# A change to a kernel

A Trainium2 kernel in Tile for eight cores. Each change is traced through the code before it is run; then its result is given, and at the end why.

## The reference

~~~python
import math
import jax, jax.numpy as jnp
from jax import lax
import numpy as np
D_MODEL = 1024
BATCH = 1
SEQ = 256
DEPTH = 1
POOL_WIDTH = D_MODEL // 2
POOL_WINDOWS = (2, 4, 8, 16)
N_POOL_GROUPS = 4
POOL_GROUP = POOL_WIDTH // N_POOL_GROUPS
HEAD_DIM = 64
N_Q_HEADS = (D_MODEL // 2) // HEAD_DIM
N_KV_HEADS = N_Q_HEADS // 4
Q_PER_KV = N_Q_HEADS // N_KV_HEADS
ATTN_WIDTH = N_Q_HEADS * HEAD_DIM
KV_WIDTH = N_KV_HEADS * HEAD_DIM
WINDOW = 128
BLOCK = 128
N_BUCKETS = 32
MAX_DISTANCE = 128
N_EXPERTS = 32
TOP_K = 4
D_FF = D_MODEL
SWIGLU_LIMIT = 7.0
SWIGLU_ALPHA = 1.702
RMS_EPS = 1e-5
IN_WIDTH = POOL_WIDTH + ATTN_WIDTH + 2 * KV_WIDTH + 2 * D_MODEL
SPLITS = (POOL_WIDTH,
          POOL_WIDTH + ATTN_WIDTH,
          POOL_WIDTH + ATTN_WIDTH + KV_WIDTH,
          POOL_WIDTH + ATTN_WIDTH + 2 * KV_WIDTH,
          POOL_WIDTH + ATTN_WIDTH + 2 * KV_WIDTH + D_MODEL)
kernel_name = "hybrid_pool_swa_sink_moe"
def rmsnorm(x, g):
    xf = x.astype(jnp.float32)
    y = xf * lax.rsqrt(jnp.mean(xf * xf, axis=-1, keepdims=True) + RMS_EPS)
    return (y * g.astype(jnp.float32)).astype(x.dtype)
def t5_bucket(dist):
    max_exact = N_BUCKETS // 2
    d = np.maximum(dist, 1).astype(np.float32)
    large = max_exact + (np.log(d / max_exact) / math.log(MAX_DISTANCE / max_exact)
                         * (N_BUCKETS - max_exact)).astype(np.int32)
    large = np.minimum(large, N_BUCKETS - 1)
    return np.where(dist < max_exact, dist, large).astype(np.int32)
def multiscale_pool(u, pool_w, pool_scale):
    B, S, _ = u.shape
    ug = u.reshape(B, S, N_POOL_GROUPS, POOL_GROUP).astype(jnp.float32)
    cs = jnp.cumsum(ug, axis=1)
    cs0 = jnp.pad(cs, ((0, 0), (1, 0), (0, 0), (0, 0)))
    pos = jnp.arange(1, S + 1, dtype=jnp.float32)
    means = []
    for g, w in enumerate(POOL_WINDOWS):
        lo = jnp.pad(cs0[:, :S + 1 - w, g], ((0, 0), (w - 1, 0), (0, 0)))
        cnt = jnp.minimum(pos, float(w))[None, :, None]
        means.append((cs[:, :, g] - lo) / cnt)
    z = (jnp.stack(means, axis=2) - ug).astype(u.dtype)
    z = jnp.einsum('bsgc,gcd->bsgd', z, pool_w)
    return z.reshape(B, S, POOL_WIDTH) * pool_scale
def sliding_window_attention(q, k, v, sinks, rel_bias):
    B, S, _ = q.shape
    nb = S // BLOCK
    qb = q.reshape(B, nb, BLOCK, N_KV_HEADS, Q_PER_KV, HEAD_DIM)
    k4 = k.reshape(B, S, N_KV_HEADS, HEAD_DIM)
    v4 = v.reshape(B, S, N_KV_HEADS, HEAD_DIM)
    pad = ((0, 0), (BLOCK, 0), (0, 0), (0, 0))
    kp, vp = jnp.pad(k4, pad), jnp.pad(v4, pad)
    blk = (B, nb, BLOCK, N_KV_HEADS, HEAD_DIM)
    kb = jnp.concatenate([kp[:, :S].reshape(blk), k4.reshape(blk)], axis=2)
    vb = jnp.concatenate([vp[:, :S].reshape(blk), v4.reshape(blk)], axis=2)
    qi = np.arange(BLOCK)[:, None]
    kj = np.arange(2 * BLOCK)[None, :]
    dist = BLOCK + qi - kj
    in_band = (dist >= 0) & (dist < WINDOW)
    bucket = t5_bucket(np.clip(dist, 0, None))
    bias = jnp.transpose(rel_bias[bucket].astype(jnp.float32), (2, 0, 1))
    bias = bias.reshape(N_KV_HEADS, Q_PER_KV, BLOCK, 2 * BLOCK)
    kpos = (np.arange(nb)[:, None, None] - 1) * BLOCK + kj[None]
    mask = in_band[None] & (kpos >= 0)
    scores = jnp.einsum('bnqhgd,bnkhd->bnhgqk', qb, kb,
                        preferred_element_type=jnp.float32) * (HEAD_DIM ** -0.5)
    scores = jnp.where(mask[None, :, None, None], scores + bias[None, None], -1e30)
    sink = jnp.broadcast_to(sinks.astype(jnp.float32).reshape(1, 1, N_KV_HEADS, Q_PER_KV, 1, 1),
                            scores.shape[:-1] + (1,))
    probs = jax.nn.softmax(jnp.concatenate([scores, sink], axis=-1), axis=-1)[..., :-1]
    out = jnp.einsum('bnhgqk,bnkhd->bnqhgd', probs.astype(v.dtype), vb)
    return out.reshape(B, S, ATTN_WIDTH)
def clamped_swiglu(hu):
    glu, lin = hu[..., ::2], hu[..., 1::2]
    glu = jnp.minimum(glu, SWIGLU_LIMIT)
    lin = jnp.clip(lin, -SWIGLU_LIMIT, SWIGLU_LIMIT)
    return glu * jax.nn.sigmoid(SWIGLU_ALPHA * glu) * (lin + 1.0)
def moe(h, w_router, b_router, w_up, b_up, w_down, b_down):
    B, S, D = h.shape
    t = h.reshape(-1, D)
    logits = (t @ w_router + b_router).astype(jnp.float32)
    top_vals, top_idx = lax.top_k(logits, TOP_K)
    top_w = jax.nn.softmax(top_vals, axis=-1)
    gates = jnp.einsum('tk,tke->te', top_w, jax.nn.one_hot(top_idx, N_EXPERTS, dtype=jnp.float32))
    out = jnp.zeros((t.shape[0], D), jnp.float32)
    for e in range(N_EXPERTS):
        act = clamped_swiglu(t @ w_up[e] + b_up[e])
        out = out + gates[:, e:e + 1] * (act @ w_down[e] + b_down[e]).astype(jnp.float32)
    return out.astype(h.dtype).reshape(B, S, D)
def setup_float32(seed: int = 0) -> dict:
    key = jax.random.key(0)
    ks = jax.random.split(key, 20)
    f32 = jnp.float32
    n = lambda k, shape, s: jax.random.normal(k, shape, f32) * s
    return {
        "x": n(ks[0], (BATCH, SEQ, D_MODEL), 1.0),
        "norm1_g": 1.0 + n(ks[1], (DEPTH, D_MODEL), 0.02),
        "w_in": n(ks[2], (DEPTH, D_MODEL, IN_WIDTH), D_MODEL ** -0.5),
        "pool_w": n(ks[3], (DEPTH, N_POOL_GROUPS, POOL_GROUP, POOL_GROUP), POOL_GROUP ** -0.5),
        "pool_scale": 1.0 + n(ks[4], (DEPTH, POOL_WIDTH), 0.02),
        "w_pool_proj": n(ks[5], (DEPTH, POOL_WIDTH, D_MODEL), POOL_WIDTH ** -0.5),
        "sinks": n(ks[6], (DEPTH, N_Q_HEADS), 1.0),
        "w_attn_proj": n(ks[7], (DEPTH, ATTN_WIDTH, D_MODEL), ATTN_WIDTH ** -0.5),
        "w_out": n(ks[8], (DEPTH, D_MODEL, D_MODEL), D_MODEL ** -0.5),
        "norm2_g": 1.0 + n(ks[9], (DEPTH, D_MODEL), 0.02),
        "w_router": n(ks[10], (DEPTH, D_MODEL, N_EXPERTS), D_MODEL ** -0.5),
        "b_router": n(ks[11], (DEPTH, N_EXPERTS), 0.01),
        "w_up": n(ks[12], (DEPTH, N_EXPERTS, D_MODEL, 2 * D_FF), D_MODEL ** -0.5),
        "b_up": n(ks[13], (DEPTH, N_EXPERTS, 2 * D_FF), 0.01),
        "w_down": n(ks[14], (DEPTH, N_EXPERTS, D_FF, D_MODEL), D_FF ** -0.5),
        "b_down": n(ks[15], (DEPTH, N_EXPERTS, D_MODEL), 0.01),
        "rel_bias": n(ks[16], (N_BUCKETS, N_Q_HEADS), 0.5),
        "final_g": 1.0 + n(ks[17], (D_MODEL,), 0.02),
    }
def reference_float32(x, norm1_g, w_in, pool_w, pool_scale, w_pool_proj, sinks, w_attn_proj, w_out,
              norm2_g, w_router, b_router, w_up, b_up, w_down, b_down, rel_bias, final_g):
    for l in range(DEPTH):
        h = rmsnorm(x, norm1_g[l])
        u, q, k, v, g_pool, g_attn = jnp.split(h @ w_in[l], SPLITS, axis=-1)
        y_pool = multiscale_pool(u, pool_w[l], pool_scale[l]) @ w_pool_proj[l]
        y_attn = sliding_window_attention(q, k, v, sinks[l], rel_bias) @ w_attn_proj[l]
        mixed = jax.nn.sigmoid(g_pool) * y_pool + jax.nn.sigmoid(g_attn) * y_attn
        x = x + mixed @ w_out[l]
        x = x + moe(rmsnorm(x, norm2_g[l]), w_router[l], b_router[l], w_up[l], b_up[l],
                    w_down[l], b_down[l])
    return rmsnorm(x, final_g)
_drawn_inputs = setup_float32
def setup_float32(seed=0):
    import zlib
    import numpy as np
    out = dict(_drawn_inputs(seed))
    spreads = {}
    factors = {'sinks': 2.829, 'b_up': 8.0, 'b_down': 8.0, 'final_g': 2.871}
    for name, (base, spread) in spreads.items():
        noise = np.random.default_rng([zlib.crc32(name.encode()), seed]).standard_normal(out[name].shape)
        drawn = base * np.exp(spread * noise) if base else spread * noise
        out[name] = __import__('jax').numpy.asarray(drawn.astype(out[name].dtype))
    for name, factor in factors.items():
        out[name] = (out[name] * factor).astype(out[name].dtype)
    return out
def setup_inputs():
    return {k: jnp.asarray(v).astype(jnp.bfloat16) for k, v in setup_float32(0).items()}
def reference(**inputs):
    out = reference_float32(**{k: v.astype(jnp.float32) for k, v in inputs.items()})
    return jax.tree.map(lambda v: v.astype(jnp.bfloat16), out)
~~~

## The kernel

This version passes the check below. Lines that stand in the diff are not repeated here, as marked.

~~~python
import math
import numpy as np
import ml_dtypes
from concourse import mybir, bass
G8 = [list(range(8))]
C = ("core_a", "core_b", "hbm")
AF = mybir.ActivationFunctionType
OP = mybir.AluOpType
BF = mybir.dt.bfloat16
F32 = mybir.dt.float32
AX = mybir.AxisListType
def input_shard_spec():
    return {
        "w_up": (None, C, None, None),
        "w_down": (None, C, None, None),
        "b_up": (None, C, None),
        "b_down": (None, C, None),
        "w_attn_proj": (None, None, C),
        "w_pool_proj": (None, None, C),
        "w_out": (None, C, None),
    }
def t5_bucket(dist):
    d = np.maximum(dist, 1).astype(np.float32)
    large = 16 + (np.log(d / 16) / math.log(128 / 16) * 16).astype(np.int32)
# ... lines 25 to 36 stand in the diff
            onehot[t5_bucket(np.array([255 - i]))[0], i] = 1.0
        else:
            onehot[32, i] = 1.0
    band = np.zeros((4, 256, 256), np.float32)
    for g, w in enumerate((2, 4, 8, 16)):
        for s in range(256):
            lo = max(0, s - w + 1)
# ... lines 44 to 54 stand in the diff
    x = ins["x"][0]
    w_in = ins["w_in"][0]
    out = outs[0][0]
# ... lines 58 to 67 stand in the diff
    warm = st([128, 1], F32, "warm")
    nc.gpsimd.memset(warm[:], 0.0)
    nc.scalar.activation(warm[:], warm[:], AF.Exp)
# ... lines 71 to 78 stand in the diff
    nc.sync.dma_start(out=wA[:, :, 0:64], in_=wv[:, :, bass.ds(pid * 64 + 512, 64)])
# ... lines 80 to 87 stand in the diff
    nc.sync.dma_start(out=rb[:], in_=ins["rel_bias"][:, bass.ds(pid, 1)])
    BB = st([128, 386], BF, "BB")
    sk1 = st([128, 1], BF, "sk1")
# ... lines 91 to 103 stand in the diff
    wd_d = ins["w_down"][0]
    wu, wd = [], []
    stream = []
    def piece(out_, in_):
        d = nc.sync.dma_start(out=out_, in_=in_)
        if len(stream) >= 4:
            tc.add_manual_dep(d.ins, stream[-4].ins.name, mybir.DependencyInfo(mybir.DependencyClass.Sync, mybir.DependencyReason.DATA), reason="throttle")
        stream.append(d)
    def extra(n):
# ... lines 113 to 119 stand in the diff
            nc.sync.dma_start(out=pw[:], in_=ins["pool_w"][0].rearrange("g (p k) d -> (g p) k d", k=4))
        if n == 4:
            nc.sync.dma_start(out=wpp[:], in_=ins["w_pool_proj"][0].rearrange("(g d) f -> d g f", d=128))
        if n == 5:
# ... lines 124 to 136 stand in the diff
            for k in range(4):
# ... lines 138 to 147 stand in the diff
            if e < 3:
                for q in range(2):
                    piece(t[:, 2 * k + q, :], wdv[:, 2 * k + q, :])
# ... lines 151 to 170 stand in the diff
    bp = bank([128, 384])
    nc.tensor.matmul(bp[:], rbw[:], oh[:], start=True, stop=True)
    vrow = st([128, 384], BF, "vrow")
    nc.vector.tensor_copy(vrow[:], bp[:])
    nc.scalar.dma_start(out=skew[:, :], in_=vrow[:])
    sk = skew[:, :].flatten()[127 : 127 + 128 * 383].rearrange("(p w) -> p w", w=383)
    nc.scalar.dma_start(out=BB[:, 129:385], in_=sk[:, 0:256])
    nc.gpsimd.tensor_copy(BB[:, 128:129], sk1[:])
    nc.gpsimd.tensor_copy(BB[:, 385:386], sk1[:])
    nc.gpsimd.tensor_copy(BB[:, 0:128], BB[:, 257:385])
    ssq = st([128, 2], F32, "ssq")
# ... lines 182 to 187 stand in the diff
        nc.gpsimd.tensor_tensor(rs1[:, b : b + 1], rs1[:, b : b + 1], mhalf[:], OP.pow)
        nc.vector.tensor_scalar(xn[:, b, :], xs[:, b, :], rs1[:, b : b + 1], None, OP.mult)
# ... lines 190 to 196 stand in the diff
        for j in range(8):
            nc.tensor.matmul(qp[:, i, :], wA[:, j, i * 64 : i * 64 + 64], hT[:, j, :], start=(j == 0), stop=(j == 7))
    nc.vector.tensor_scalar(qk[:, 0, :], qp[:, 0, :], 0.125, None, OP.mult)
    nc.scalar.copy(qk[:, 1, :], qp[:, 1, :])
    vu = st([128, 2, 128], BF, "vu")
    vp = bank([128, 2, 128])
    for b in range(2):
        for j in range(8):
            nc.tensor.matmul(vp[:, b, :], hT[:, j, b * 128 : (b + 1) * 128], wA[:, j, 128:256], start=(j == 0), stop=(j == 7))
    nc.scalar.copy(vu[:], vp[:])
    sp = bank([128, 386])
    nc.tensor.matmul(sp[:], ident, BB[:], start=True, stop=False, skip_group_check=True)
    nc.tensor.matmul(sp[:, 0:128], qk[:, 0, 0:128], qk[:, 1, 0:128], start=False, stop=True, skip_group_check=True)
    nc.tensor.matmul(sp[:, 129:385], qk[:, 0, 128:256], qk[:, 1, :], start=False, stop=True, skip_group_check=True)
    nmx = st([128, 2], F32, "nmx")
    nc.vector.tensor_reduce(nmx[:, 0:1], sp[:, 0:129], AX.X, OP.max, negate=True)
    nc.vector.tensor_reduce(nmx[:, 1:2], sp[:, 129:386], AX.X, OP.max, negate=True)
    pe = st([128, 386], BF, "pe")
    den = st([128, 2], F32, "den")
    nc.scalar.activation(pe[:, 0:129], sp[:, 0:129], AF.Exp, bias=nmx[:, 0:1], accum_out=den[:, 0:1])
    nc.scalar.activation(pe[:, 129:386], sp[:, 129:386], AF.Exp, bias=nmx[:, 1:2], accum_out=den[:, 1:2])
    rden = st([128, 2], F32, "rden")
    nc.vector.reciprocal(rden[:], den[:])
    pn = st([128, 3, 128], BF, "pn")
    nc.vector.tensor_scalar(pn[:, 0, :], pe[:, 0:128], rden[:, 0:1], None, OP.mult)
    nc.vector.tensor_scalar(pn[:, 1:3, :].rearrange("p a b -> p (a b)"), pe[:, 129:385], rden[:, 1:2], None, OP.mult)
    tp = bank([128, 3, 128], BF)
    for i in range(3):
        nc.tensor.transpose(tp[:, i, :], pn[:, i, :], ident)
    pT = st([128, 3, 128], BF, "pT")
    nc.vector.tensor_copy(pT[:], tp[:])
    az = bank([128, 256])
    for b in range(2):
        nc.tensor.matmul(az[64:128, :], vu[:, b, 64:128], band[:, b, :], start=(b == 0), stop=(b == 1), skip_group_check=True)
    nc.tensor.matmul(az[0:64, 0:128], vu[:, 0, 0:64], pT[:, 0, :], start=True, stop=True, skip_group_check=True)
    nc.tensor.matmul(az[0:64, 128:256], vu[:, 0, 0:64], pT[:, 1, :], start=True, stop=False, skip_group_check=True)
    nc.tensor.matmul(az[0:64, 128:256], vu[:, 1, 0:64], pT[:, 2, :], start=False, stop=True, skip_group_check=True)
    azs = st([128, 256], BF, "azs")
    nc.vector.tensor_copy(azs[:], az[:])
    G1 = st([128, 8, 256], BF, "G1")
    def exchange(stream, dst, src, **kw):
        with tc.collective(replica_groups=G8, shared_outs=[dst], sems=1, stream=stream) as cc:
            (r,) = cc.sems
            inc = cc.remote_dma_broadcast_einops(dst, src, remote_sem=r, **kw)
            cc.wait_inc(r, inc, acquire=[dst])
    exchange("s0", G1[:], azs[:], repeat="R p f -> S p R f")
    th = st([128, 2, 256], F32, "th")
    gp = bank([128, 2, 256])
    for i in range(2):
        for j in range(8):
            nc.tensor.matmul(gp[:, i, :], wG[:, j, i * 128 : i * 128 + 128], hT[:, j, :], start=(j == 0), stop=(j == 7))
    nc.scalar.activation(th[:], gp[:], AF.Tanh, scale=0.5)
    tp = bank([128, 4, 128], BF)
    for k in range(4):
# ... lines 251 to 257 stand in the diff
        for k in range(4):
            c = 4 * h + k
            nc.tensor.matmul(mp[64:128, k, :], pwT[:, c * 16 : c * 16 + 16, :].rearrange("d p k -> d (p k)"), wpp[:, c // 2, :], start=True, stop=True)
        nc.scalar.copy(M[64:128, 4 * h : 4 * h + 4, :], mp[64:128])
    ya = bank([128, 256])
    yp = bank([128, 256])
    for c in range(8):
        nc.tensor.matmul(ya[:], wap[:, c, :], G1[0:64, c, :], start=(c == 0), stop=(c == 7))
        nc.tensor.matmul(yp[:], M[64:128, c, :], G1[64:128, c, :], start=(c == 0), stop=(c == 7))
    m1 = st([128, 256], F32, "m1")
    m2 = st([128, 256], F32, "m2")
    mx = st([128, 256], BF, "mx")
# ... lines 270 to 291 stand in the diff
            nc.tensor.matmul(acc[:], ident, dst[:, r, :], start=False, stop=(r == 7))
        return acc
    def norm_scale(acc, name):
        sq = st([128, 256], BF, name + "_sq")
# ... lines 296 to 302 stand in the diff
        return r
    R1 = st([128, 8, 256], BF, "R1")
    acc = reduce_scatter(wpart, R1, xo[:], ident)
    x2 = st([128, 256], F32, "x2")
# ... lines 307 to 317 stand in the diff
    for k in range(2):
        nc.tensor.transpose(tpf[:, k, :], h2[:, k * 128 : (k + 1) * 128], identf[:])
    h2T = st([128, 2, 128], F32, "h2T")
# ... lines 321 to 327 stand in the diff
    nc.vector.max(top[:], lg[:])
    ntop = st([32, 1], F32, "ntop")
    nc.vector.tensor_scalar(ntop[:], top[:, 0:1], -1.0, None, OP.mult)
    ex = st([32, 32], F32, "ex")
    nc.scalar.activation(ex[:], lg[:], AF.Exp, bias=ntop[:])
    gs = st([32, 32], F32, "gs")
    gsum = st([32, 1], F32, "gsum")
    nc.vector.scalar_tensor_tensor(gs[:], lg[:], top[:, 3:4], ex[:], OP.is_ge, OP.mult, accum_out=gsum[:])
    grc = st([32, 1], F32, "grc")
    nc.vector.reciprocal(grc[:], gsum[:])
# ... lines 338 to 344 stand in the diff
    for a in range(2):
        nc.tensor.matmul(pp[:, a, :], (strict if a == 0 else incl), m[:, 0, :], start=True, stop=False)
# ... lines 347 to 352 stand in the diff
    for e in range(4):
        for a in range(2):
            nc.vector.tensor_scalar(P[:, e, a, :], iota1[:, 0:64], pos[:, a, e : e + 1], None, OP.is_equal)
# ... lines 356 to 460 stand in the diff
~~~

## The check

Each version is built for the chip and then run in the instruction-level simulator with its race detector on. The run must end, and the outputs must be finite and agree with the reference within bounds. A version can fail by a data race, a semaphore race, a deadlock, NaN or inf, wrong values, a read of memory that it has not written, or a refusal by the build. The simulator fills memory that was never written with NaN and refuses most reads of bytes that still belong to an earlier tile. Tile gives a tile its slot at its first write; tiles of one tag take their slots in the order in which the code first writes them, while other ready work may be reordered; a deadlock over slots is found when the kernel is built.

## Change 1, to the kernel above

~~~diff
--- before.py
+++ after.py
@@ -25,12 +25,6 @@
     large = np.minimum(large, 31)
     return np.where(dist < 16, dist, large).astype(np.int32)
 def constants():
-    eye = np.eye(128, dtype=np.float32)
-    iota1 = np.tile(np.concatenate([np.arange(1, 65), np.arange(1, 65)]).astype(np.float32), (128, 1))
-    strict = np.triu(np.ones((128, 128), np.float32), 1)
-    incl = np.triu(np.ones((128, 128), np.float32), 0)
-    quad = np.kron(np.eye(32, dtype=np.float32), np.ones((4, 4), np.float32))
-    main = np.concatenate([eye, iota1, strict, incl, quad], 1)
     onehot = np.zeros((33, 384), np.float32)
     for i in range(384):
         if 128 <= i <= 255:
@@ -44,11 +38,10 @@
             band[g, lo : s + 1, s] = 1.0 / min(s + 1, w)
             band[g, s, s] -= 1.0
     b = ml_dtypes.bfloat16
-    return main.astype(b), onehot.astype(b), band.astype(b)
+    return onehot.astype(b), band.astype(b)
 def kernel(tc, ins, outs):
     nc = tc.nc
-    main_np, onehot_np, band_np = constants()
-    c_main = nc.inline_tensor(main_np, name="c_main")
+    onehot_np, band_np = constants()
     c_onehot = nc.inline_tensor(onehot_np, name="c_onehot")
     c_band = nc.inline_tensor(band_np, name="c_band")
     skew = nc.dram_tensor("skew_rows", [128, 384], BF)
@@ -58,10 +51,13 @@
     sb = tc.alloc_tile_pool(name="sb", bufs=1)
     wpool = tc.alloc_tile_pool(name="wp", bufs=8)
     wk = tc.alloc_tile_pool(name="wk", bufs=2)
-    ps = tc.alloc_tile_pool(name="ps", bufs=8, space=bass.MemoryType.PSUM)
+    ps = tc.alloc_tile_pool(name="ps", bufs=4, space=bass.MemoryType.PSUM)
+    tags = ["bk", "acc"]
     def bank(shape, dt=F32):
-        return ps.tile(shape, dt, name="bk", tag="bk")
-    share = {"xs": "b0", "O": "b0", "xn": "b1", "part": "b1", "R1": "b1", "hT": "b7", "bu": "b7", "wap": "b8", "bd": "b8", "G1": "b2", "R2": "b2", "wpart": "b3", "full": "b3", "wA": "b4", "Y": "b4", "wG": "b5", "t2": "b5", "th": "b6", "S": "b6"}
+        t = tags[0]
+        tags.append(tags.pop(0))
+        return ps.tile(shape, dt, name="bk", tag=t)
+    share = {"xs": "b0", "partA": "b0", "fin": "b0", "wpart": "b0", "xn": "b1", "R1": "b1", "fullA": "b1", "hT": "b7", "bu": "b7", "wap": "b8", "bd": "b8", "G1": "b2", "R2A": "b2", "wA": "b4", "Y": "b4", "wG": "b5", "t2": "b5", "th": "b6", "S": "b6", "wo": "b9", "R2B": "b9", "fullB": "b10", "M": "b10", "m1": "c1", "x3A": "c1", "m2": "c2", "partB": "c2", "qk": "c3", "h2": "c3", "pwT": "c4", "P": "c4", "pw": "c5", "h2T": "c5", "wpp": "c6", "wrf": "c6", "vrow": "c7", "pn": "c7", "pT": "c8", "oh": "c8", "grow": "c9", "PG": "c9"}
     def st(shape, dt, name):
         return sb.tile(shape, dt, name=name, tag=share.get(name, name))
     pid = nc.sync.partition_id()
@@ -71,8 +67,15 @@
     xs = st([128, 2, 1024], BF, "xs")
     for b in range(2):
         nc.sync.dma_start(out=xs[:, b, :], in_=x[b * 128 : (b + 1) * 128, :])
-    cm = st([128, 640], BF, "cm")
-    nc.scalar.dma_start(out=cm[:], in_=c_main[:, :])
+    ones = st([128, 128], BF, "ones")
+    nc.gpsimd.memset(ones[:], 1.0)
+    def mask(name, pattern, op, base, mul):
+        t = st([128, 128], BF, name)
+        nc.gpsimd.affine_select(t[:], ones[:], pattern, op, 0.0, base=base, channel_multiplier=mul)
+        return t[:]
+    mhalf = st([128, 1], F32, "mhalf")
+    nc.gpsimd.memset(mhalf[:], -0.5)
+    ident = mask("ident", [[-1, 128]], OP.is_equal, 0, 1)
     wA = st([128, 8, 256], BF, "wA")
     wG = st([128, 8, 256], BF, "wG")
     wv = w_in.rearrange("(j p) f -> p j f", p=128)
@@ -80,8 +83,9 @@
     nc.sync.dma_start(out=wA[:, :, 64:128], in_=wv[:, :, bass.ds((pid // 4) * 64 + 1024, 64)])
     nc.sync.dma_start(out=wA[:, :, 128:192], in_=wv[:, :, bass.ds((pid // 4) * 64 + 1152, 64)])
     nc.sync.dma_start(out=wA[:, :, 192:256], in_=wv[:, :, bass.ds(pid * 64, 64)])
-    g1 = st([128, 8], BF, "g1")
-    nc.scalar.dma_start(out=g1[:], in_=ins["norm1_g"][0].rearrange("(j p) -> p j", p=128))
+    rows = st([12, 128], BF, "rows")
+    nc.scalar.dma_start(out=rows[0:8, :], in_=ins["norm1_g"][0].rearrange("(j p) -> j p", p=128))
+    nc.scalar.dma_start(out=rows[8:12, :], in_=ins["pool_scale"][0].rearrange("(g d) -> g d", d=128))
     oh = st([33, 384], BF, "oh")
     nc.scalar.dma_start(out=oh[:], in_=c_onehot[:, :])
     rb = st([32, 1], BF, "rb")
@@ -91,13 +95,12 @@
     nc.sync.dma_start(out=sk1[:], in_=ins["sinks"][0, bass.ds(pid, 1)].partition_broadcast(128))
     band = st([128, 2, 256], BF, "band")
     pw = st([128, 4, 128], BF, "pw")
-    psc = st([128, 4], BF, "psc")
     wpp = st([128, 4, 128], BF, "wpp")
     wap = st([64, 8, 128], BF, "wap")
     wo = st([128, 1024], BF, "wo")
     xo = st([128, 256], BF, "xo")
-    g2 = st([128, 256], BF, "g2")
-    gf = st([128, 256], BF, "gf")
+    xo_view = x.rearrange("(a s q) f -> s a q f", a=2, s=8)
+    grow = st([4, 3, 256], BF, "grow")
     wr = st([128, 8, 32], BF, "wr")
     br = st([32, 32], BF, "br")
     wu_d = ins["w_up"][0]
@@ -113,7 +116,6 @@
         if n == 1:
             nc.sync.dma_start(out=wG[:, :, 0:128], in_=wv[:, :, bass.ds(pid * 128 + 1280, 128)])
             nc.sync.dma_start(out=band[:], in_=c_band[bass.ds(pid // 2, 1)].rearrange("o (b p) s -> p (o b) s", p=128))
-            nc.sync.dma_start(out=psc[:], in_=ins["pool_scale"][0].rearrange("(g d) -> d g", d=128))
         if n == 2:
             nc.sync.dma_start(out=wG[:, :, 128:256], in_=wv[:, :, bass.ds(pid * 128 + 2304, 128)])
         if n == 3:
@@ -124,13 +126,14 @@
             nc.sync.dma_start(out=wap[:], in_=ins["w_attn_proj"][0].rearrange("(c r) f -> r c f", r=64))
         if n == 6:
             nc.sync.dma_start(out=wo[:], in_=ins["w_out"][0])
-            nc.sync.dma_start(out=xo[:], in_=x.rearrange("t (c f) -> (t c) f", c=4)[bass.ds(pid * 128, 128), :])
+            for c in range(4):
+                nc.sync.dma_start(out=xo[c * 32 : c * 32 + 32, :], in_=xo_view[bass.ds(pid, 1), :, :, c * 256 : c * 256 + 256].rearrange("s a q f -> (s a) q f"))
             nc.sync.dma_start(out=wr[:], in_=ins["w_router"][0].rearrange("(j p) e -> p j e", p=128))
-            nc.sync.dma_start(out=g2[:], in_=ins["norm2_g"][0].rearrange("(o c f) -> o c f", o=1, c=4).broadcast_to([32, 4, 256]))
+            nc.sync.dma_start(out=grow[:, 0, :], in_=ins["norm2_g"][0].rearrange("(c f) -> c f", c=4))
+            nc.sync.dma_start(out=grow[:, 1, :], in_=ins["final_g"].rearrange("(c f) -> c f", c=4))
+            nc.sync.dma_start(out=grow[:, 2, 0:64], in_=ins["final_g"][768:1024].rearrange("(c f) -> c f", c=4))
             nc.sync.dma_start(out=br[:], in_=ins["b_router"][0].partition_broadcast(32))
-        if n == 7:
-            nc.sync.dma_start(out=gf[:], in_=ins["final_g"].rearrange("(o c f) -> o c f", o=1, c=4).broadcast_to([32, 4, 256]))
-    for e in range(4):
+    def load_up(e, after=lambda n: None):
         halves = []
         for h in range(2):
             t = wpool.tile([128, 4, 2048], BF, name="w", tag="w")
@@ -138,10 +141,10 @@
                 for q in range(2):
                     qs = slice(q * 1024, (q + 1) * 1024)
                     piece(t[:, k, qs], wu_d[e].rearrange("(j p) f -> p j f", p=128)[:, 4 * h + k, qs])
-                if e == 0:
-                    extra(4 * h + k + 1)
+                after(4 * h + k + 1)
             halves.append(t)
         wu.append(halves)
+    def load_down(e):
         t = wpool.tile([128, 8, 1024], BF, name="w", tag="w")
         wdv = wd_d[e].rearrange("(j p) f -> p j f", p=128)
         for k in range(4):
@@ -151,20 +154,33 @@
             else:
                 piece(t[:, :, k * 256 : (k + 1) * 256], wdv[:, :, k * 256 : (k + 1) * 256])
         wd.append(t)
-    ident = cm[:, 0:128]
-    iota1 = cm[:, 128:256]
-    strict = cm[:, 256:384]
-    incl = cm[:, 384:512]
-    quad = st([128, 128], F32, "quad")
-    nc.gpsimd.tensor_copy(quad[:], cm[:, 512:640])
+    load_up(0, extra)
+    load_up(1)
+    load_down(0)
+    load_up(2)
+    load_down(1)
+    load_up(3)
+    load_down(2)
+    load_down(3)
+    strict = mask("strict", [[1, 128]], OP.is_gt, 0, -1)
+    incl = mask("incl", [[1, 128]], OP.is_ge, 0, -1)
+    iota1t = st([128, 2, 64], BF, "iota1")
+    nc.gpsimd.iota(iota1t[:], [[0, 2], [1, 64]], base=1, channel_multiplier=0, allow_small_or_imprecise_dtypes=True)
+    iota1 = iota1t[:].rearrange("p a b -> p (a b)")
     identf = st([128, 128], F32, "identf")
-    nc.gpsimd.tensor_copy(identf[:], cm[:, 0:128])
-    mhalf = st([128, 1], F32, "mhalf")
-    nc.gpsimd.memset(mhalf[:], -0.5)
+    nc.gpsimd.tensor_copy(identf[:], ident)
+    quad = st([128, 4, 32], F32, "quad")
+    nc.gpsimd.tensor_add(quad[:, 0, :], identf[:, 0:32], identf[:, 32:64])
+    nc.gpsimd.tensor_add(quad[:, 1, :], identf[:, 64:96], identf[:, 96:128])
+    nc.gpsimd.tensor_add(quad[:, 0, :], quad[:, 0, :], quad[:, 1, :])
+    for c in range(1, 4):
+        nc.gpsimd.tensor_copy(quad[:, c, :], quad[:, 0, :])
     sel = st([4, 4, 128], BF, "sel")
-    nc.gpsimd.tensor_copy(sel[:], cm[0:4, 0:4].unsqueeze(2).to_broadcast([4, 4, 128]))
+    nc.gpsimd.tensor_copy(sel[:], ident[0:4, 0:4].unsqueeze(2).to_broadcast([4, 4, 128]))
     sel2 = st([4, 4, 128], BF, "sel2")
     nc.gpsimd.tensor_scalar(sel2[:], sel[:], 2.0, None, OP.mult)
+    blk = st([4, 4, 32], BF, "blk")
+    nc.gpsimd.tensor_copy(blk[:], sel[:, :, 0:32])
     rbw = st([33, 128], BF, "rbw")
     nc.gpsimd.memset(rbw[32:33, :], -1e30)
     nc.vector.tensor_copy(rbw[0:32, :], rb[:].to_broadcast([32, 128]))
@@ -182,6 +198,11 @@
     xn = st([128, 2, 1024], BF, "xn")
     rs1 = st([128, 2], F32, "rs1")
     hT = st([128, 8, 256], BF, "hT")
+    cols = st([128, 12], BF, "cols")
+    tp = bank([128, 12], BF)
+    nc.tensor.transpose(tp[:], rows[:], ident[0:12, 0:12])
+    nc.vector.tensor_copy(cols[:], tp[:])
+    g1, psc = cols[:, 0:8], cols[:, 8:12]
     for b in range(2):
         nc.scalar.activation(xn[:, b, :], xs[:, b, :], AF.Square, accum_out=ssq[:, b : b + 1])
         nc.vector.tensor_scalar(rs1[:, b : b + 1], ssq[:, b : b + 1], 1.0 / 1024, 1e-5, OP.mult, OP.add)
@@ -190,7 +211,7 @@
         tp = bank([128, 8, 128], BF)
         for j in range(8):
             nc.tensor.transpose(tp[:, j, :], xn[:, b, j * 128 : (j + 1) * 128], ident)
-        nc.vector.tensor_tensor(hT[:, :, b * 128 : (b + 1) * 128], tp[:], g1[:].unsqueeze(2).to_broadcast([128, 8, 128]), OP.mult)
+        nc.vector.tensor_tensor(hT[:, :, b * 128 : (b + 1) * 128], tp[:], g1.unsqueeze(2).to_broadcast([128, 8, 128]), OP.mult)
     qk = st([64, 2, 256], BF, "qk")
     qp = bank([64, 2, 256])
     for i in range(2):
@@ -251,7 +272,7 @@
         nc.tensor.transpose(tp[:, k, :], pw[:, k, :], ident)
     pwT = st([128, 128, 4], BF, "pwT")
     for k in range(4):
-        nc.vector.tensor_tensor(pwT[:, :, k].rearrange("d (g p) -> d g p", g=4), tp[:, k, :].rearrange("d (g p) -> d g p", g=4), psc[:].unsqueeze(2).to_broadcast([128, 4, 32]), OP.mult)
+        nc.vector.tensor_tensor(pwT[:, :, k].rearrange("d (g p) -> d g p", g=4), tp[:, k, :].rearrange("d (g p) -> d g p", g=4), psc.unsqueeze(2).to_broadcast([128, 4, 32]), OP.mult)
     M = st([128, 8, 128], BF, "M")
     for h in range(2):
         mp = bank([128, 4, 128])
@@ -270,22 +291,30 @@
     nc.vector.scalar_tensor_tensor(m1[:], th[:, 0, :], 1.0, yp[:], OP.add, OP.mult)
     nc.vector.scalar_tensor_tensor(m2[:], th[:, 1, :], 1.0, ya[:], OP.add, OP.mult)
     nc.vector.tensor_add(mx[:], m1[:], m2[:])
+    gains = st([128, 2, 256], F32, "gains")
+    gainB = st([128, 64], F32, "gainB")
+    gb_ = bank([128, 2, 256])
+    nc.tensor.matmul(gb_[:].rearrange("p a b -> p (a b)"), blk[:].rearrange("p a b -> p (a b)"), grow[:, 0:2, :].rearrange("p a b -> p (a b)"), start=True, stop=True)
+    nc.scalar.copy(gains[:], gb_[:])
+    gb_ = bank([128, 64])
+    nc.tensor.matmul(gb_[:], blk[:].rearrange("p a b -> p (a b)"), grow[:, 2, 0:64], start=True, stop=True)
+    nc.scalar.copy(gainB[:], gb_[:])
     bu = st([4, 2048], BF, "bu")
     bd = st([4, 1024], BF, "bd")
     nc.gpsimd.dma_start(out=bu[:], in_=ins["b_up"][0])
     nc.gpsimd.dma_start(out=bd[:], in_=ins["b_down"][0])
-    wpart = st([128, 2, 1024], BF, "wpart")
+    wpart = st([128, 4, 2, 256], BF, "wpart")
     for a in range(2):
         for n in range(2):
             pb = bank([128, 512])
-            nc.tensor.matmul(pb[:], mx[:, a::2], wo[:, n * 512 : (n + 1) * 512], start=True, stop=True)
+            nc.tensor.matmul(pb[:], mx[:, a * 128 : a * 128 + 128], wo[:, n * 512 : (n + 1) * 512], start=True, stop=True)
             if n == 0:
-                nc.vector.tensor_scalar(wpart[:, a, 0:512], pb[:], 0.5, None, OP.mult)
+                nc.vector.tensor_scalar(wpart[:, 0:2, a, :], pb[:].rearrange("p (c f) -> p c f", c=2), 0.5, None, OP.mult)
             else:
-                nc.scalar.mul(wpart[:, a, 512:1024], pb[:], 0.5)
-    RSP = "R (S q) a (c f) -> S (q a c) R f"
+                nc.scalar.mul(wpart[:, 2:4, a, :], pb[:].rearrange("p (c f) -> p c f", c=2), 0.5)
+    RSP = "R (S q) c a f -> S (c a q) R f"
     def reduce_scatter(src, dst, extra, extra_ident):
-        exchange("s1", dst[:], src[:], rearrange=RSP, sizes=dict(q=16, c=4))
+        exchange("s1", dst[:], src[:], rearrange=RSP, sizes=dict(q=16))
         acc = bank([128, 256])
         nc.tensor.matmul(acc[:], extra_ident, extra, start=True, stop=False)
         for r in range(8):
@@ -296,7 +325,7 @@
         s = st([128, 1], F32, name + "_s")
         nc.scalar.activation(sq[:], acc, AF.Square, accum_out=s[:])
         tot = bank([128, 1])
-        nc.tensor.matmul(tot[:], quad[:], s[:], start=True, stop=True)
+        nc.tensor.matmul(tot[:], quad[:].rearrange("p c f -> p (c f)"), s[:], start=True, stop=True)
         r = st([128, 1], F32, name + "_r")
         nc.vector.tensor_scalar(r[:], tot[:], 1.0 / 1024, 1e-5, OP.mult, OP.add)
         nc.gpsimd.tensor_tensor(r[:], r[:], mhalf[:], OP.pow)
@@ -307,11 +336,16 @@
     nc.vector.tensor_copy(x2[:], acc[:])
     r2 = norm_scale(acc[:], "n2")
     h2 = st([128, 256], F32, "h2")
-    nc.vector.scalar_tensor_tensor(h2[:], x2[:], r2[:], g2[:], OP.mult, OP.mult)
+    nc.vector.scalar_tensor_tensor(h2[:], x2[:], r2[:], gains[:, 0, :], OP.mult, OP.mult)
     h2b = st([128, 256], BF, "h2b")
     nc.vector.tensor_copy(h2b[:], h2[:])
-    t2 = st([128, 2, 1024], BF, "t2")
-    exchange("s2", t2[:], h2b[:], repeat="R (q a c) f -> S (R q) a (c f)", sizes=dict(a=2, c=4))
+    t2 = st([128, 4, 2, 256], BF, "t2")
+    exchange("s2", t2[:], h2b[:], repeat="R (c a q) f -> S (R q) c a f", sizes=dict(a=2, c=4))
+    x2B = st([128, 64], F32, "x2B")
+    xb = bank([128, 64])
+    for c in range(4):
+        nc.tensor.matmul(xb[c * 32 : c * 32 + 32, :], identf[96:128, 96:128], x2[96:128, c * 64 : c * 64 + 64], start=True, stop=True, skip_group_check=True, tile_position=(96, c * 32))
+    nc.vector.tensor_copy(x2B[:], xb[:])
     wrf = st([128, 8, 32], F32, "wrf")
     nc.gpsimd.tensor_copy(wrf[:], wr[:])
     tpf = bank([128, 2, 128])
@@ -321,7 +355,7 @@
     nc.vector.tensor_copy(h2T[:], tpf[:])
     lp = bank([32, 32])
     for j in range(8):
-        nc.tensor.matmul(lp[:], h2T[:, j % 2, (j // 2)::4], wrf[:, j, :], start=(j == 0), stop=(j == 7))
+        nc.tensor.matmul(lp[:], h2T[:, j % 2, (j // 2) * 32 : (j // 2) * 32 + 32], wrf[:, j, :], start=(j == 0), stop=(j == 7))
     lg = st([32, 32], F32, "lg")
     nc.vector.tensor_add(lg[:], lp[:], br[:])
     top = st([32, 8], F32, "top")
@@ -338,7 +372,7 @@
     gsb = st([32, 32], F32, "gsb")
     nc.vector.tensor_scalar(gsb[:], gs[:], grc[:], 0.5, OP.mult, OP.mult)
     gt = st([128, 2, 4], F32, "gt")
-    exchange("s3", gt[:], gsb[:], rearrange="R (q a) (S e) -> S (R q) a e", sizes=dict(a=2, e=4))
+    exchange("s3", gt[:], gsb[:], rearrange="R (a q) (S e) -> S (R q) a e", sizes=dict(a=2, e=4))
     m = st([128, 2, 4], BF, "m")
     nc.vector.tensor_scalar(m[:], gt[:], 0.0, None, OP.is_gt)
     pp = bank([128, 2, 4])
@@ -347,6 +381,11 @@
         nc.tensor.matmul(pp[:, a, :], strict, m[:, 1, :], start=False, stop=True)
     pos = st([128, 2, 4], F32, "pos")
     nc.vector.scalar_tensor_tensor(pos[:], pp[:], 1.0, m[:], OP.add, OP.mult)
+    cb = bank([1, 4])
+    for a in range(2):
+        nc.tensor.matmul(cb[:], ones[:, 0:1], m[:, a, :], start=(a == 0), stop=(a == 1))
+    most = st([1, 1], mybir.dt.int32, "most")
+    nc.vector.tensor_reduce(most[:], cb[:], AX.X, OP.max)
     P = st([128, 4, 2, 64], BF, "P")
     PG = st([128, 4, 2, 128], BF, "PG")
     S = st([128, 4, 2, 128], BF, "S")
@@ -356,105 +395,157 @@
     for e in range(4):
         for a in range(2):
             nc.vector.tensor_scalar(PG[:, e, a, :], iota1, pos[:, a, e : e + 1], gt[:, a, e : e + 1], OP.is_equal, OP.mult)
-    xgs = {}
-    def gather(e):
+    tags[:] = ["bk"]
+    acc4 = [[ps.tile([128, 4, 128], F32, name="acc", tag="acc") for _ in range(2)] for _ in range(2)]
+    ALL = slice(0, 4)
+    def gather(onehot):
         xg = wk.tile([128, 8, 64], BF, name="xg")
         gb = bank([128, 8, 64])
         for j in range(8):
             for a in range(2):
-                nc.tensor.matmul(gb[:, j, :], t2[:, a, j * 128 : (j + 1) * 128], P[:, e, a, :], start=(a == 0), stop=(a == 1))
+                nc.tensor.matmul(gb[:, j, :], t2[:, j // 2, a, j % 2 * 128 : j % 2 * 128 + 128], onehot[:, a, :], start=(a == 0), stop=(a == 1))
         nc.scalar.copy(xg[:], gb[:])
-        xgs[e] = xg
-    def up(e):
-        xg = xgs[e]
-        actT = wk.tile([128, 8, 64], BF, name="actT")
-        act = wk.tile([128, 2, 256], BF, name="act")
+        return xg
+    def up(e, xg, w, tag="act"):
+        act = wk.tile([128, 2, 256], BF, name="act", tag=tag)
         g = wk.tile([128, 2, 256], BF, name="g")
         t = wk.tile([128, 2, 256], BF, name="t")
         l = wk.tile([128, 2, 256], BF, name="l")
-        tps = bank([128, 4, 128], BF)
-        for k in range(2):
-            b_ = bank([128, 512])
+        bks = [bank([128, 512]) for _ in range(2)]
+        def mm(j, k):
             for h in range(2):
                 cs = slice((2 * k + h) * 512, (2 * k + h + 1) * 512)
-                nc.tensor.matmul(b_[64 * h : 64 * h + 64, :], sel[:, e, 0:64], bu[:, cs], start=True, stop=False, skip_group_check=True)
-            for j in range(8):
-                for h in range(2):
-                    cs = slice((2 * k + h) * 512, (2 * k + h + 1) * 512)
-                    nc.tensor.matmul(b_[64 * h : 64 * h + 64, :], xg[:, j, :], wu[e][j // 4][:, j % 4, cs], start=False, stop=(j == 7), skip_group_check=True)
+                o = bks[k][64 * h : 64 * h + 64, :]
+                if j < 0:
+                    nc.tensor.matmul(o, sel[:, e, 0:64], bu[:, cs], start=True, stop=False, skip_group_check=True)
+                else:
+                    nc.tensor.matmul(o, xg[:, j, :], w[j // 4][:, j % 4, cs], start=False, stop=(j == 7), skip_group_check=True)
+        for j in range(-1, 8):
+            for k in range(2):
+                mm(j, k)
+        for k in range(2):
+            b_ = bks[k]
             nc.vector.tensor_scalar(g[:, k, :], b_[:, 0::2], 7.0, None, OP.min)
             nc.scalar.activation(t[:, k, :], g[:, k, :], AF.Tanh, scale=0.851)
             nc.vector.tensor_scalar(l[:, k, :], b_[:, 1::2], 7.0, -7.0, OP.min, OP.max)
             nc.vector.scalar_tensor_tensor(l[:, k, :], l[:, k, :], 1.0, g[:, k, :], OP.add, OP.mult)
             nc.vector.scalar_tensor_tensor(act[:, k, :], t[:, k, :], 1.0, l[:, k, :], OP.add, OP.mult)
-        return act, tps, actT
-    def flip(act, tps, actT):
+        return act
+    def flip(act, tag="actT"):
+        actT = wk.tile([128, 8, 64], BF, name="actT", tag=tag)
+        tps = bank([128, 4, 128], BF)
         for k in range(2):
             for i in range(2):
                 nc.tensor.transpose(tps[:, 2 * k + i, :], act[:, k, i * 128 : (i + 1) * 128], ident)
-            nc.scalar.copy(actT[:, 4 * k : 4 * k + 4, :].rearrange("p (h i) s -> p i h s", h=2), tps[:, 2 * k : 2 * k + 2, :].rearrange("p i (h s) -> p i h s", h=2))
+        nc.scalar.copy(actT[:].rearrange("p (k h i) s -> p k i h s", k=2, h=2), tps[:].rearrange("p (k i) (h s) -> p k i h s", k=2, h=2))
         return actT
-    def down(e, act, qs):
+    def down(e, act, w, dst, qs):
         b_ = bank([128, 4, 128])
-        for h in range(2):
-            o = b_[64 * h : 64 * h + 64, qs, :]
-            cv = lambda ap: ap.rearrange("p (q h i) -> p q h i", q=4, h=2)[:, qs, h, :]
-            nc.tensor.matmul(o, sel2[:, e, 0:64], cv(bd[:, :]), start=True, stop=False, skip_group_check=True)
+        def mm(lhsT, r, **kw):
+            for h in range(2):
+                nc.tensor.matmul(b_[64 * h : 64 * h + 64, qs, :], lhsT, r.rearrange("p (q h i) -> p q h i", q=4, h=2)[:, qs, h, :], skip_group_check=True, **kw)
+        mm(sel2[:, e, 0:64], bd[:, :], start=True, stop=False)
         for j in range(8):
+            mm(act[:, j, :], w[:, j, :], start=False, stop=(j == 7))
+        nc.scalar.copy(dst[:, qs, :], b_[:, qs, :])
+    def scatter(s_, y, qs, start=False):
+        for a in range(2):
             for h in range(2):
-                o = b_[64 * h : 64 * h + 64, qs, :]
-                cv = lambda ap: ap.rearrange("p (q h i) -> p q h i", q=4, h=2)[:, qs, h, :]
-                nc.tensor.matmul(o, act[:, j, :], cv(wd[e][:, j, :]), start=False, stop=(j == 7), skip_group_check=True)
-        nc.scalar.copy(Y[:, e, qs, :], b_[:, qs, :])
+                nc.tensor.matmul(acc4[a][h][:, qs, :], s_[64 * h : 64 * h + 64, a, :], y[64 * h : 64 * h + 64, qs, :], start=start, stop=True, skip_group_check=True)
     Y = st([128, 4, 4, 128], BF, "Y")
-    O = st([128, 2, 1024], BF, "O")
-    part = st([128, 2, 1024], BF, "part")
-    def hview(t, a, h, qs):
-        return t[:, a, :].rearrange("p (q h i) -> p q h i", q=4, h=2)[:, qs, h, :]
-    def scatter(es, dst, qs, base=None):
+    def spread(dst, src):
+        tb = bank([128, 2, 128], BF)
         for a in range(2):
-            bks = [bank([128, 4, 128]) for _ in range(2)]
-            if base is not None:
-                for h in range(2):
-                    nc.tensor.matmul(bks[h][:, qs, :], ident, hview(base, a, h, qs), start=True, stop=False)
-            for i, e in enumerate(es):
-                for h in range(2):
-                    nc.tensor.matmul(bks[h][:, qs, :], S[64 * h : 64 * h + 64, e, a, :], Y[64 * h : 64 * h + 64, e, qs, :], start=(base is None and i == 0), stop=(i == len(es) - 1))
-            nc.vector.tensor_copy(hview(dst, a, 0, qs), bks[0][:, qs, :])
-            nc.scalar.copy(hview(dst, a, 1, qs), bks[1][:, qs, :])
-    ALL = slice(0, 4)
-    gather(0)
-    tb = bank([128, 4, 2, 128], BF)
-    for e in range(4):
-        act = up(e)
-        if e < 3:
-            gather(e + 1)
-        act = flip(*act)
+            nc.tensor.transpose(tb[:, a, :], src[:, a, :], ident)
+        nc.scalar.copy(dst, tb[:])
+    acts = [up(0, gather(P[:, 0]), wu[0])]
+    for e in range(3):
+        acts.append(up(e + 1, gather(P[:, e + 1]), wu[e + 1]))
         if e == 0:
             for ee in range(4):
+                spread(S[:, ee], PG[:, ee])
+        if e < 2:
+            down(e, flip(acts[e]), wd[e], Y[:, e], ALL)
+            scatter(S[:, e], Y[:, e], ALL, start=(e == 0))
+    ow = [wpool.tile([128, 4, 2048], BF, name="w", tag="w") for _ in range(2)]
+    od = wpool.tile([128, 8, 1024], BF, name="w", tag="w")
+    count = nc.values_load(most[0:1, 0:1], min_val=0, max_val=256)
+    with tc.If(count > 64):
+        for e in range(4):
+            for h in range(2):
+                nc.sync.dma_start(out=ow[h][:], in_=wu_d[e].rearrange("(j p) f -> p j f", p=128)[:, 4 * h : 4 * h + 4, :])
+            nc.sync.dma_start(out=od[:], in_=wd_d[e].rearrange("(j p) f -> p j f", p=128))
+            for r in range(1, 4):
+                pr = wk.tile([128, 2], F32, name="pr")
+                nc.vector.tensor_scalar(pr[:], pos[:, :, e], -64.0 * r, None, OP.add)
+                P2 = wk.tile([128, 2, 64], BF, name="P2")
+                PG2 = wk.tile([128, 2, 128], BF, name="PG2")
                 for a in range(2):
-                    nc.tensor.transpose(tb[:, ee, a, :], PG[:, ee, a, :], ident)
-            nc.scalar.copy(S[:], tb[:])
-        if e < 3:
-            down(e, act, ALL)
-        else:
-            scatter([0, 1, 2], O, ALL)
-            down(e, act, slice(0, 3))
-            scatter([3], part, slice(0, 3), base=O)
-            down(e, act, slice(3, 4))
-            scatter([3], part, slice(3, 4), base=O)
-    R2 = st([128, 8, 256], BF, "R2")
-    exchange("s4", R2[:], part[:], rearrange=RSP, sizes=dict(q=16, c=4))
-    acc = bank([128, 256])
-    for r in range(8):
-        nc.tensor.matmul(acc[:], ident, R2[:, r, :], start=(r == 0), stop=(r == 7))
-    x3 = st([128, 256], F32, "x3")
-    nc.vector.tensor_add(x3[:], acc[:], x2[:])
-    rf = norm_scale(x3[:], "nf")
-    of = st([128, 256], BF, "of")
-    nc.vector.scalar_tensor_tensor(of[:], x3[:], rf[:], gf[:], OP.mult, OP.mult)
-    full = st([128, 2, 1024], BF, "full")
-    exchange("s5", full[:], of[:], repeat="R (q a c) f -> S (R q) a (c f)", sizes=dict(a=2, c=4))
-    nc.sync.dma_start(out=out.rearrange("(p a) d -> p a d", a=2), in_=full[:])
+                    nc.vector.tensor_scalar(P2[:, a, :], iota1[:, 0:64], pr[:, a : a + 1], None, OP.is_equal)
+                    nc.vector.tensor_scalar(PG2[:, a, :], iota1, pr[:, a : a + 1], gt[:, a, e : e + 1], OP.is_equal, OP.mult)
+                S2 = wk.tile([128, 2, 128], BF, name="S2")
+                spread(S2[:], PG2)
+                a_ = flip(up(e, gather(P2), ow, "act2"), "actT2")
+                Y2 = wk.tile([128, 4, 128], BF, name="Y2")
+                down(e, a_, od, Y2, ALL)
+                scatter(S2, Y2, ALL)
+    a2 = flip(acts[2])
+    a3 = flip(acts[3])
+    down(2, a2, wd[2], Y[:, 2], ALL)
+    scatter(S[:, 2], Y[:, 2], ALL)
+    partA = st([128, 3, 2, 256], BF, "partA")
+    partB = st([128, 4, 2, 64], BF, "partB")
+    for q in range(4):
+        down(3, a3, wd[3], Y[:, 3], slice(q, q + 1))
+        scatter(S[:, 3], Y[:, 3], slice(q, q + 1))
+        for a in range(2):
+            for h in range(2):
+                if q == 3:
+                    dst, src = partB[:, 2 * h : 2 * h + 2, a, :], acc4[a][h][:, q, :].rearrange("p (c f) -> p c f", c=2)
+                else:
+                    dst, src = partA[:, q, a, h * 128 : h * 128 + 128], acc4[a][h][:, q, :]
+                (nc.scalar.copy if h else nc.vector.tensor_copy)(dst, src)
+    R2A = st([96, 8, 256], BF, "R2A")
+    R2B = st([128, 8, 64], BF, "R2B")
+    ofA = st([96, 256], BF, "ofA")
+    ofB = st([128, 66], BF, "ofB")
+    fullA = st([128, 3, 2, 256], BF, "fullA")
+    fullB = st([128, 4, 2, 66], BF, "fullB")
+    sA = st([128, 1], F32, "sA")
+    sB = st([128, 1], F32, "sB")
+    x3A = st([96, 256], F32, "x3A")
+    x3B = st([128, 64], F32, "x3B")
+    sqA = st([96, 256], BF, "sqA")
+    sqB = st([128, 64], BF, "sqB")
+    nc.gpsimd.memset(sA[:], 0.0)
+    exchange("s4", R2A[:], partA[:], rearrange=RSP, sizes=dict(q=16))
+    exchange("s6", R2B[:], partB[:], rearrange=RSP, sizes=dict(q=16))
+    tags[:] = ["bk"]
+    def total(n, src):
+        b_ = bank([n, src.shape[2]])
+        for r in range(8):
+            nc.tensor.matmul(b_[:], ident[0:n, 0:n], src[:, r, :], start=(r == 0), stop=(r == 7))
+        return b_
+    aA = total(96, R2A)
+    nc.vector.tensor_add(x3A[:], aA[:], x2[0:96, :])
+    nc.scalar.activation(sqA[:], x3A[:], AF.Square, accum_out=sA[0:96, :])
+    nc.vector.tensor_mul(ofA[:], x3A[:], gains[0:96, 1, :])
+    exchange("s5", fullA[:], ofA[:], repeat="R (c a q) f -> S (R q) c a f", sizes=dict(a=2, c=3))
+    aB = total(128, R2B)
+    nc.vector.tensor_add(x3B[:], aB[:], x2B[:])
+    nc.vector.tensor_mul(ofB[:, 0:64], x3B[:], gainB[:])
+    nc.scalar.activation(sqB[:], x3B[:], AF.Square, accum_out=sB[:])
+    nc.vector.tensor_add(ofB[:, 64:66].bitcast(F32), sA[:], sB[:])
+    exchange("s7", fullB[:], ofB[:], repeat="R (c a q) f -> S (R q) c a f", sizes=dict(a=2, c=4))
+    rf = st([128, 2], F32, "rf")
+    nc.vector.tensor_reduce(rf[:], fullB[:, :, :, 64:66].bitcast(F32).rearrange("p c a o -> p a (c o)"), AX.X, OP.add)
+    nc.vector.tensor_scalar(rf[:], rf[:], 1.0 / 1024, 1e-5, OP.mult, OP.add)
+    nc.gpsimd.tensor_tensor(rf[:], rf[:], mhalf[:].to_broadcast([128, 2]), OP.pow)
+    fin = st([128, 2, 1024], BF, "fin")
+    ov = out.rearrange("(a p) d -> p a d", a=2)
+    for a in range(2):
+        nc.vector.tensor_scalar(fin[:, a, 0:768].rearrange("p (c f) -> p c f", c=3), fullA[:, :, a, :], rf[:, a : a + 1], None, OP.mult)
+        nc.scalar.mul(fin[:, a, 768:1024].rearrange("p (c f) -> p c f", c=4), fullB[:, :, a, 0:64], rf[:, a : a + 1])
+        nc.sync.dma_start(out=ov[:, a, :], in_=fin[:, a, :])
     for p_ in (ps, wk, wpool, sb):
         p_.release()
~~~

### Trace

1. The diff, in order.
   - `constants`: drops `c_main`; the masks are now built on the chip.
   - Pools: `ps` becomes `bufs=4` under two tags, `bk` and `acc` (4 + 4 banks). `share` is rewritten.
   - `ones`, `ident`, `strict`, `incl`, `iota1`, `identf`, `quad`, `blk`: gpsimd builds.
   - `rows` → `cols`: one transpose replaces the `g1` and `psc` loads. `grow` → `gains`/`gainB`: matmuls replace the `g2` and `gf` loads.
   - Weight loads: order up0, up1, d0, up2, d1, up3, d2, d3 on 8 `w` slots.
   - Token layout: from (q a c) to (c a q), touching `xo`, `wpart`, `RSP`, `t2`, the router and `gt`.
   - `cb`/`most`, `tc.If(count > 64)`, `ow`, `od`: overflow path.
   - MoE: scatter accumulates in `acc4`. The tail is split into A (768 columns) and B (256 columns) on streams s4 to s7.

2. Masks. `ident` uses pattern -1, multiplier 1 and `is_equal`: p - j = 0, the identity. `strict` keeps j - p > 0 and `incl` keeps j - p >= 0, which are the two `triu` tables removed. The iota `[[0, 2], [1, 64]]`, base 1, gives 1..64 twice. `quad[:, 0, :]` sums four 32-column blocks of `identf`, so it is 1 where p % 32 = j, then is copied for c = 1..3. In the new layout p = c*32 + a*16 + q, so p % 32 names the token and the sum over c is right. These ops have SBUF operands only, as the Trainium skill's PSUM page demands of GpSimd. Closed.

3. `cols`: rows 0..7 hold `norm1_g`, rows 8..11 `pool_scale`; both DMAs write all 128 columns. The transpose with `ident[0:12, 0:12]` gives column j = `norm1_g[j*128+p]` and column 8+g = `pool_scale[g*128+d]`. Twelve bf16 columns is an even, contiguous count, so each element lands at its own address.

4. `gains`: does the matmul read unwritten parts of `grow`? It reads `grow[:, 0:2, :]` and `grow[:, 2, 0:64]`, exactly the three DMA targets. `blk[k, c, q]` is 1 where k = c, so partition c*32+aq gets row c. The first output is 512 fp32, one bank. `gainB` on partition c*32+aq is `final_g[768 + c*64 + f]`, the layout B needs.

5. Does the layout agree everywhere? Token = a*128 + S*16 + q.
   - `xo_view` "(a s q) f" with s = pid, filled at c*32: (c a q).
   - `wpart` uses `mx[:, a*128 : a*128+128]`, so partition = (S q); `RSP` sends it to (c a q).
   - `t2` lands on (R q) with axes c, a; `gather` takes `t2[:, j // 2, a, j % 2 * 128 ...]`: j = 0 gives c 0, first half; j = 5 gives c 2, second half; j = 7 gives c 3, second half.
   - Router: `h2T[:, j % 2, (j // 2) * 32 ...]` picks feature j*128 + p for 32 tokens (a q).
   - `gt` splits "(a q)" likewise, and `out` uses "(a p) d". All agree.

6. Shared single-slot tags, in write order: b0 xs, wpart, partA, fin; b1 xn, R1, fullA; b2 G1, R2A; b9 wo, R2B; b10 M, fullB; c2 m2, partB; c8 oh, pT; c9 grow, PG. Each predecessor's last read precedes its successor's first write in the code: `wo` ends at the `wpart` matmuls, `M` at `yp`, `grow` at `gainB`, `oh` at `bp`, `hT` (b7, then `bu`) at `gp`. No tile waits on one behind it in its own tag. The exchanges name their destinations in `shared_outs`, as s0 to s3 do.

7. Space is tight, so in bytes per partition, padded to 32. Shared tags: six of 4096, five of 2048, six of 1024, two of 768 = 42496. Unshared `sb` tiles (largest `gains` 2048; `sel`, `sel2`, `band`, `x2` 1024 each; two at 800): 17792. `wk`: eight tags of 1024, plus P2 256, PG2 512, S2 512, Y2 1024, pr 32 = 10528, times 2 = 21056. `wp`: 8 × 16384 = 131072. Total 212416. The Trainium skill's SBUF page leaves about 208 KiB after the scratch, in practice about 212,800. It fits by about 400 bytes.

8. `w` slots: up0, up1, d0, up2, d1 are 2+2+1+2+1 = 8. up3 waits for up0's release, d2 and d3 for up1's. Compute runs up(0), up(1), down(0), up(2), down(1), up(3), so each wait is on earlier work. At the `If` only wd[2] and wd[3] are live; `ow` and `od` need three of six free slots. `act`, 2 slots: act 2 needs flip(acts[0]), act 3 needs flip(acts[1]); both are traced earlier. The overflow path uses `act2`/`actT2`, so it does not queue behind acts[2] and acts[3]. No cycle.

9. PSUM. After `tags[:] = ["bk"]` the four `acc4` tiles hold all `acc` slots; every earlier `acc` tile is read out before. `up` takes two `bk` banks, `gather`, `down`, `flip` one each. Could scatter's h = 0 and h = 1, different row tiles, hit one bank? They write `acc4[a][0]` and `acc4[a][1]`, different banks. e = 0 uses `start=True` over the whole bank, so later `start=False` writes accumulate; expert 3's single-q slices find their bits set. `down`'s two starts lie on partitions 0-63 and 64-127, different quadrants.

10. `xb`: four fp32 matmuls from row tile 96 into column tiles 0, 32, 64, 96 of one bank. The TensorE page's positions include 96; the row tile is the same in all four, and each start clears its own quadrant. Partition c*32+aq receives `x2[96+aq, c*64+f]`, matching `gainB` and `partB`.

11. Overflow. `cb` counts tokens per expert; `most` is their maximum. `pr = pos - 64r` against 1..64 for r = 1..3 covers ranks 65..256. If the branch is skipped, `ow` and `od` are read nowhere else.

12. Tail. For q = 0..2 `partA[:, q, a, h*128...]` is filled for both h; q = 3 fills `partB[:, 2h:2h+2]`. R2A has 3*2*16 = 96 partitions. Is `sA[96:128]` unwritten when added to `sB`? `nc.gpsimd.memset(sA[:], 0.0)` covers it. Summing `sA + sB` over c gives three A terms and four B terms, the full 1024 features. The bitcast pair starts at byte 128 with row pitch 132, both multiples of 4. Those fp32 bits travel as bf16, and a low half may look like a NaN pattern, but only copies touch that view; `tensor_reduce` reads it as F32.

13. Weighing: no certain fault was found. The riskiest new access is the read of `fullB[:, :, :, 64:66]`, closed by the `tensor_add` into `ofB[:, 64:66].bitcast(F32)` and by the s7 exchange. Next come the margin of about 400 bytes and the int32 output of the max reduction. The forecast is that it passes.

Verdict before the run: it passes the check (chance of passing: 75 in 100).

### Result

The version produced NaN or inf.

~~~text
concourse.bass_interp.WorkerFailure: Worker process crashed during simulation: 3 (exit code 1), 5 (exit code 1)
Worker 3 raised bass_rust.NonfiniteError: ofB_2557 has 3 nan elements, 0.03551136363636364%
(The other workers' errors are in this exception's `raised`, and on stderr.)
~~~

## Trying a fix

Worker 3 raised: `ofB_2557` has 3 NaN elements. 0.0355% is 3 of 128 * 66 = 8448, so the bf16 tile is judged element by element. Columns 0 to 63 are bf16 products; `nc.vector.tensor_add(ofB[:, 64:66].bitcast(F32), sA[:], sB[:])`, the line at fault, lays an fp32 sum over the other two. The sum's low 16 bits are arbitrary mantissa bits; where bits 7 to 14 are all ones and the lowest seven are not all zero, they read as a bf16 NaN. That has 127 chances in 32768 per partition. Step 12 saw the pattern but trusted copies to ignore it; the s7 exchange carries the tile as bf16. The text names worker 5 without its numbers. A repair must send only finite bf16 values yet keep precision: a rounded high part and its remainder, summed at the receiver.

~~~diff
--- before.py
+++ after.py
@@ -536,8 +536,13 @@
     nc.vector.tensor_mul(ofB[:, 0:64], x3B[:], gainB[:])
     nc.scalar.activation(sqB[:], x3B[:], AF.Square, accum_out=sB[:])
-    nc.vector.tensor_add(ofB[:, 64:66].bitcast(F32), sA[:], sB[:])
+    nc.vector.tensor_add(sA[:], sA[:], sB[:])
+    nc.vector.tensor_copy(ofB[:, 64:65], sA[:])
+    nc.vector.scalar_tensor_tensor(ofB[:, 65:66], ofB[:, 64:65], -1.0, sA[:], OP.mult, OP.add)
     exchange("s7", fullB[:], ofB[:], repeat="R (c a q) f -> S (R q) c a f", sizes=dict(a=2, c=4))
     rf = st([128, 2], F32, "rf")
-    nc.vector.tensor_reduce(rf[:], fullB[:, :, :, 64:66].bitcast(F32).rearrange("p c a o -> p a (c o)"), AX.X, OP.add)
+    rlo = st([128, 2], F32, "rlo")
+    nc.vector.tensor_reduce(rf[:], fullB[:, :, :, 64:65].rearrange("p c a o -> p a (c o)"), AX.X, OP.add)
+    nc.vector.tensor_reduce(rlo[:], fullB[:, :, :, 65:66].rearrange("p c a o -> p a (c o)"), AX.X, OP.add)
+    nc.vector.tensor_add(rf[:], rf[:], rlo[:])
     nc.vector.tensor_scalar(rf[:], rf[:], 1.0 / 1024, 1e-5, OP.mult, OP.add)
     nc.gpsimd.tensor_tensor(rf[:], rf[:], mhalf[:].to_broadcast([128, 2]), OP.pow)
~~~

Both extra columns are now ordinary finite bf16 numbers, and the pair keeps about 16 significant bits of each partial sum, ample for the final scale. The exchange keeps its shape and counts. `rlo` adds 32 bytes per partition, which step 7's margin of about 400 covers. The remaining risk is a fault after s7 that the stop hid, such as a wrong value or a race in the final writes; the patched operations themselves follow forms already in the kernel. Chance of passing: 84 in 100.

The patched version passed the check.

The run confirms that the check now meets no NaN or inf on the way and that the outputs hold. It does not show which instruction met the check, and the patched version was not run on a chip. The patch only quiets the check: in the version before it, the fp32 bits would reach the F32 read unchanged on a chip. It gives up the exact fp32 sum and 32 bytes per partition. "A repair must send only finite bf16 values" is too narrow: a tile declared F32 could carry the sum whole, though no run tried it.

## Why change 1 failed

The check lists NaN or inf as a failure, and the message names a tile that is no output. Together they show the deciding rule: values on the way must in general be finite too, in the dtype of the view through which an instruction or a DMA reads them. A finite fp32 sum laid across two BF elements need not meet it, since its low half can read as NaN.

Before the change no printed line laid fp32 bits into a BF tile. The sum of squares stayed in F32 tiles inside `norm_scale`, and `of`, the tile that s5 sent, held rounded bf16 results.

On a chip only the checker objects: s7 moves the bytes unchanged, `tensor_reduce` reads them as F32, and the other reads of `fullB` stop at column 64.

The trace in hindsight. Step 12 went wrong. It reached the place and wrote that "a low half may look like a NaN pattern, but only copies touch that view". It then closed the suspicion on the unchecked belief that the finiteness check passes over what a copy reads. The check's text does not except values on the way, and `ofB = st([128, 66], BF, "ofB")` fixes the dtype of `ofB[:]`, the view without a bitcast that s7 reads. Counted over all cores, 254 of 65536 patterns across 8 × 128 sums give about four expected hits if the low bits are evenly spread, so a failure was close to certain.

Step 13 then named the later read of these bits, in `fullB`, as the riskiest access and called it closed by the `tensor_add` and the s7 exchange; that `tensor_add` is the line that causes the fault.

The space total holds on recount: 42496 + 17792 + 21056 + 131072 = 212416 bytes, about 400 below the limit of about 212,800. With its new tile `rlo`, the patched version keeps 32 bytes less. Step 12's sum of three A terms and four B terms is right as well, and the patched version keeps it, adding the remainders separately.

To carry over. When a change packs fp32 bits into a bf16 tile through a bitcast, check whether any instruction or DMA reads those bits through a bf16 view, where the simulator's finiteness test sees them as bf16, and count how many low-half patterns are NaN or inf across all partitions and cores.
